# A change to a kernel

A Trainium2 kernel in raw Bass. Each change is traced through the code before it is run; then its result is given, and at the end why.

## The inputs

From the reference program:

~~~python
D_MODEL = 1024
BATCH = 1
SEQ = 256
DEPTH = 2
DEC_BATCH = 8
DEC_SEQ = 1
PAST_LEN = 2048
PAGE_SIZE = 128
A_HEADS = 6
A_NOPE = 64
A_ROPE = 32
A_VDIM = 64
Q_LORA = 256
KV_LORA = 128
ATTN_QBLOCK = 128
B_HEADS = 6
B_HDIM = 64
DIL_PATTERNS = ((128, 1), (512, 4), (2048, 16))
B_MAX_WINDOW = 2048
C_CH = 256
C_WIDTH = 31
A_WIDTH = A_HEADS * A_VDIM
B_WIDTH = B_HEADS * B_HDIM
MIX_WIDTH = A_WIDTH + B_WIDTH + C_CH
IN_COLS = Q_LORA + KV_LORA + A_ROPE + 3 * B_WIDTH + 2 * C_CH
PEER_HEADS = 8
N_KEYS = 128
N_EXPERTS = N_KEYS * N_KEYS
PEER_KDIM = 256
PEER_TOPK = 16
PEER_BLOCK = 128
ROPE_THETA = 10000.0
EPS = 1e-6
NEG_INF = -1e30
kernel_name = "hymba_mla_dilated_conformer_peer_step"
~~~

The reference program's inputs, by name, type and shape:

~~~text
x_prompt: float32 [1, 256, 1024]
x_sample: float32 [8, 1, 1024]
cache_kv_latent: float32 [2, 160, 128, 128]
cache_k_rope: float32 [2, 160, 128, 32]
state_win_k: float32 [2, 8, 2048, 6, 64]
state_win_v: float32 [2, 8, 2048, 6, 64]
state_conv: float32 [2, 8, 30, 256]
page_table: int32 [8, 16]
norm_mix: float32 [2, 1024]
w_in: float32 [2, 1024, 2080]
q_norm: float32 [2, 256]
w_uq: float32 [2, 256, 576]
kv_norm: float32 [2, 128]
w_ukv: float32 [2, 128, 768]
conv_w: float32 [2, 31, 256]
conv_b: float32 [2, 256]
conv_ln_g: float32 [2, 256]
conv_ln_b: float32 [2, 256]
w_out: float32 [2, 1024, 1024]
norm_ffn: float32 [2, 1024]
peer_wq: float32 [2, 1024, 2048]
peer_subkeys: float32 [2, 8, 2, 128, 128]
peer_u: float32 [2, 16384, 1024]
peer_v: float32 [2, 16384, 1024]
norm_final: float32 [1024]
~~~

## The kernel

This version passes the check below. Parts that the changes do not touch are left out, as marked.

~~~python
from contextlib import ExitStack
import numpy as np
import concourse.bass as bass
from concourse import mybir
F32 = mybir.dt.float32
F32R = mybir.dt.float32r
I32 = mybir.dt.int32
U32 = mybir.dt.uint32
ALU = mybir.AluOpType
ACT = mybir.ActivationFunctionType
AX = mybir.AxisListType.X
P = 128
D = 1024
KD = D // P
SEQ, NB = 256, 8
# ... lines 16 to 20 left out
NH = 6
HP = NH // 2
NOPE, ROPE, LAT = 64, 32, 128
HD = 64
# ... lines 25 to 29 left out
UQ = NH * (NOPE + ROPE)
SA, SB = float((NOPE + ROPE) ** -0.5), float(HD ** -0.5)
PH, NK, TOPK = 8, 128, 16
NSUB = 2 * PH
EPS = 1e-6
NEG = -1e30
DIL = (1, 4, 16)
UN = 4
JH = NK // 2
GG = 4
NGRP = SEQ // GG
# ... lines 41 to 47 stand in the diff
    jobs += [(("z", c, t), "A") for c in range(5) for t in range(3)]
    jobs += [(("cqT", 0), "A"), (("cqT", 1), "A"), (("ckvT",), "A"), (("krT",), "A"), (("ukT",), "A")]
    jobs += [(("q", t, n), "A") for t in range(3) for n in range(2)]
    jobs += [(("qbT", g), "V") for g in range(HP)] + [(("kbT", g), "V") for g in range(HP)]
    jobs += [(("qnT", g), "A") for g in range(HP)] + [(("qrT", g), "A") for g in range(2)] + [(("qrS",), "A")]
    jobs += [(("qlT", h), "V") for h in range(NH)]
    jobs += [(("va", t), "A") for t in range(2)]
    jobs += [(("cw",), "A"), (("sc", 0), "A"), (("sc", 1), "A"), (("gT", 0), "V"), (("gT", 1), "V")]
    jobs += [(("ext",), "V")]
# ... lines 57 to 78 stand in the diff
            jobs += [(("owT",), "V"), (("wT",), "V")]
        if s == WINDOW_STEP[2] + 3:
            jobs += [(("olT",), "V")]
    jobs += [(("mT", g), "A") for g in range(2 * HP)]
    jobs += [(("os",), "V")]
    jobs += [(("yt", t), "A") for t in range(3)]
    jobs += [(("ycT", c), "V") for c in range(2)]
    jobs += [(("xo", c, t), "VVA"[t]) for c in range(2) for t in range(3)]
    jobs += [(("fT", k), "VA"[k % 2]) for k in range(KD)]
    jobs += [(("skT", g), "A") for g in range(4)]
    for g in range(4):
        jobs += [(("pq", n), "A") for n in range(4 * g, 4 * g + 4)]
        if g:
            jobs += [(("s", t, g - 1), "A") for t in (2, 0, 1)]
    jobs += [(("s", t, 3), "A") for t in (2, 0, 1)]
    jobs += [(("slot", 0), "A"), (("pT",), "A"), (("pr",), "V"), (("slot", 1), "A")]
    jobs += [(("hB", 0), "A"), (("hB", 1), "A"), (("gy",), "A")]
    return jobs
JOBS = job_plan()
NUM = {name: n for n, (name, _) in enumerate(JOBS)}
# ... lines 99 to 101 left out
READ = {}
for _n, (_name, _who) in enumerate(JOBS):
    READ[_name] = (_who, sum(w == _who for _, w in JOBS[:_n + 1]))
def program(nc, A, C, outs):
    (y_p, y_s, lat_p, kr_p, wk_p, wv_p, cv_p, lat_s, kr_s, wk_s, wv_s, cv_s) = outs
    with ExitStack() as ctx:
# ... lines 108 to 110 left out
        def sem(name):
            s = ctx.enter_context(nc.semaphore(name))
            layer_sems.append(s)
            return s
        X = sb("X", [P, 3, D])
# ... lines 116 to 122 left out
        nmx = sb("nmx", [P, 2 * NH, 2])
# ... lines 124 to 140 left out
        big = sb("big", [P, BIG + TAIL])
        O_HT, O_HP, O_SLOT = 8192, 8192 + KD * T, 8192 + KD * T + 4096
        with nc.sbuf_tensor("region", [P, O_SLOT + 3 * T], F32) as region:
# ... lines 144 to 183 left out
        kvg = cut(LAT)
        past = cut(4 * NPG * LAT).rearrange("p (b g c) -> p b g c", b=4, g=NPG)
# ... lines 186 to 189 left out
        cbias = cut(384)
        mbias = cut(384)
        prob = slotT[:, :, :].rearrange("p s t -> p (s t)")[:, 0:768].rearrange("p (s c) -> p s c", s=2)
# ... lines 193 to 215 left out
        rT = cut(512).rearrange("p (g k) -> p g k", g=4)
        PPs = cut(2 * 512).rearrange("p (s c k) -> p s c k", s=2, c=4)
# ... lines 218 to 224 left out
        cT = region[:, O_HT:O_HT + 2048].rearrange("p (g k) -> p g k", g=4)
# ... lines 226 to 231 left out
        olr = dead[:, 0:NB * LAT].rearrange("p (b c) -> p b c", b=NB)
        owS = Pm[:, 0:384]
        owS2 = PPs.rearrange("p s c k -> p (s c k)")[:, 0:384]
# ... lines 235 to 281 left out
        product = sem("product")
        moved_v = sem("moved_by_vector")
        moved_a = sem("moved_by_scalar")
# ... lines 285 to 302 left out
        nmx_ready = sem("negmax_ready")
# ... lines 304 to 376 left out
        def wait_moved(eng, *name):
            who, n = READ[name]
            eng.wait_ge(moved[who], n)
        def bank(*name):
            return ps[:, BANK[NUM[name]]]
        def arrive(eng, *name):
            eng.wait_ge(product, NUM[name] + 1)
# ... lines 384 to 396 left out
        WCH = ([("w_in", c0, n) for c0, n in ZCH] + [("w_out", 512 * c, 512) for c in range(2)]
# ... lines 398 to 405 left out
        def _(sp):
# ... lines 407 to 411 left out
            with nc.allow_non_contiguous_dma(reason="page numbers to the partitions that load them, 4 KB once"):
                for g in range(P // 8):
                    sp.dma_start(pages[8 * g:8 * g + 8, :],
                                 A["page_table"].rearrange("b g -> g b")[g:g + 1, :].to_broadcast([8, NB])).then_inc(consts_ld, 16)
            for t, (t0, n) in enumerate(TOK[:2]):
                sp.dma_start(X[:, t, :], A["x_prompt"][0, t0:t0 + n, :]).then_inc(consts_ld, 16)
            sp.dma_start(X[0:NB, 2, :], A["x_sample"].rearrange("b s d -> (b s) d")).then_inc(consts_ld, 16)
            sp.wait_ge(consts_ld, 16 * 24)
            with sp.Fori(0, DEPTH) as l:
                def load_w(n):
                    if n in (5, 6):
                        sp.wait_ge(product, NUM["ol", 2 * n - 5] + 1)
                    elif n >= 2:
                        sp.wait_ge(product, W_LAST[n - 2])
                    name, c0, k = WCH[n]
# ... lines 427 to 440 left out
                sp.dma_start(kvg, A["kv_norm"][bass.ds(l, 1)].to_broadcast([P, LAT])).then_inc(small_ld, 16)
# ... lines 442 to 457 left out
                def load_vw(b):
                    if b >= 2:
                        sp.wait_ge(product, NUM["ol", (1152 * (b - 1) - 1) // 2048] + 1)
# ... lines 461 to 482 left out
                sp.wait_ge(product, W_LAST[6])
# ... lines 484 to 491 left out
                sp.wait_ge(product, W_LAST[9])
# ... lines 493 to 520 left out
            sp.dma_start(gfin, A["norm_final"].rearrange("(o d) -> o d", o=1).to_broadcast([P, D])).then_inc(f_gld, 16)
# ... lines 522 to 527 left out
        def _(pool):
            pool.memset(ones[:, :], 1.0)
            pool.memset(stat[:, :], 1.0).then_inc(ones_set, 1)
            with pool.Fori(0, DEPTH) as l:
# ... lines 532 to 537 left out
                def load_past(b, name, done):
                    row = bass.IndirectOffsetOnAxis(ap=pidx[:, b:b + 1].bitcast(U32), axis=0)
                    dst = past_of[b] if name == "cache_kv_latent" else pastr[:, b % 4]
                    pool.indirect_dma_start(dst.rearrange("p g c -> p (g c)"), None,
                                            A[name].rearrange("l n (s t) c -> (l n s) (t c)", s=8), row).then_inc(done, 16)
# ... lines 543 to 556 left out
                put(O(lat_s, l)[:, 0, :], z[0:NB, 2, CKV:CKV + LAT])
                put(O(kr_s, l)[:, 0, :], z[0:NB, 2, KR:KR + ROPE])
                pool.wait_ge(product, W_LAST[4])
# ... lines 560 to 575 left out
                wait_moved(pool, "rT", 3)
# ... lines 577 to 589 left out
                def gather(name, b, done):
                    row = bass.IndirectOffsetOnAxis(ap=eidx[:, b:b + 1].bitcast(U32), axis=0)
                    pool.indirect_dma_start(gath[b % 2], None, A[name].rearrange("l e d -> (l e) d"), row).then_inc(done, 16)
# ... lines 593 to 606 left out
        def _(pe):
            def begin(*name):
                n = NUM[name]
# ... lines 610 to 612 left out
            def turn(*name, parts):
                o = begin(*name)
                for src, rows, cols, c0 in parts:
                    mm = pe.transpose(o[0:cols, c0:c0 + rows], src, ident[0:rows, 0:rows])
                mm.then_inc(product, 1)
            def dense(name, parts, n_out, cols, conv=False):
# ... lines 619 to 623 left out
                mm.then_inc(product, 1)
            def dense_few(name, parts, n_out, cols):
# ... lines 626 to 631 left out
                mm.then_inc(product, 1)
            def tokens(src, c0, n=128):
                return [(src[0:m, t, c0:c0 + n], m, n, t0) for t, (t0, m) in enumerate(TOK)]
            pe.wait_ge(consts_ld, 16 * 24)
            pe.wait_ge(ones_set, 1)
            with pe.Fori(0, DEPTH) as l:
# ... lines 638 to 642 left out
                for c, (c0, n) in enumerate(ZCH):
# ... lines 644 to 685 left out
                def scores(u):
                    o = begin("S", u)
                    h = u % NH
                    for i, c0 in ((0, 0), (1, 128)):
                        K = 128 * (i + 1)
                        qs = slice(128 * i, 128 * i + 128)
                        if u < NH:
                            r0 = 32 * (h % 4)
                            pe.matmul(o[:, c0:c0 + K], qlT[:, h, qs], ckvT[:, 0:K], start=True, stop=False)
                            mm = pe.matmul(o[:, c0:c0 + K], qrT[r0:r0 + 32, h // 4, qs], krT[r0:r0 + 32, 0:K], start=False, stop=True)
                        else:
                            r0 = 64 * (h % 2)
                            mm = pe.matmul(o[:, c0:c0 + K], qbT[r0:r0 + 64, h // 2, qs], kbT[r0:r0 + 64, h // 2, 0:K], start=True, stop=True)
                    mm.then_inc(product, 1)
                def turn_probs(u):
# ... lines 701 to 704 left out
                    turn("PT", u, parts=[(prob[:, u % 2, 128 * i:128 * i + 128], 128, 128, 128 * i) for i in range(3)])
                def mix_values(u):
# ... lines 707 to 712 left out
                    pe.matmul(o[:, 64:128], pt[:, 256:384], v[1], start=False, stop=True).then_inc(product, 1)
                def turn_past(b):
                    if b == 0:
                        pe.wait_ge(past_ld, l * (16 * NB) + 16 * NB)
                    if b == 4:
                        pe.wait_ge(pastb_ld, l * (16 * 4) + 16 * 4)
                    for g in range(4):
                        turn("cT", b, g, parts=[(past_of[b][:, 4 * g + i, :], 128, 128, 128 * i) for i in range(4)])
                    if b == 4:
                        pe.wait_ge(pastr_ld, l * (16 * 4) + 16 * 4)
                    turn("rT", b, parts=[(pastr[:, b % 4, 4 * g:4 * g + 4, :].rearrange("p g c -> p (g c)"), 128, 128, 128 * g) for g in range(4)])
                def score_past(b):
                    wait_moved(pe, "rT", b)
                    o = begin("SC", b)
                    for g in range(4):
                        pe.matmul(o[32 * g:32 * g + 32, :], qlS[:, b, :], cT[:, g, :], start=True, stop=False, skip_group_check=True)
                    for i in range(4):
                        for g in range(4):
                            mm = pe.matmul(o[32 * g:32 * g + NH, 128 * i:128 * i + 128], qrB[:, b, i, :], rT[:, g, :],
                                           start=False, stop=True, skip_group_check=True)
                    mm.then_inc(product, 1)
                def turn_past_probs(b):
                    pe.wait_ge(lexp_ready, b + 1)
                    turn("PP", b, parts=[(Pm[:, 128 * i:128 * i + 128], 128, 128, 128 * i) for i in range(4)])
                def mix_past(b):
                    wait_moved(pe, "PP", b)
                    o = begin("ol", b)
                    for i in range(4):
                        for g in range(4):
                            mm = pe.matmul(o[32 * g:32 * g + 32, 0:LAT], PPs[:, b % 2, i, 32 * g:32 * g + 32], past_of[b][:, 4 * g + i, :],
                                           start=(i == 0), stop=(i == 3), skip_group_check=True)
                    mm.then_inc(product, 1)
                def mix_window(n):
# ... lines 746 to 752 left out
                                pe.wait_ge(vw_ld[b], 48)
                            val = z[0:NB, 2, VB:VB + 384] if d == 3 else vw_of[b][:, d, :]
                            pe.matmul(o[32 * g:32 * g + NH, 0:384], STw[0:rows, b, d, :], val, start=False, stop=False, skip_group_check=True)
                        for g in range(4):
                            mm = pe.matmul(o[32 * g:32 * g + NH, 384:386], STw[0:rows, 4 * n + g, d, :], ones[0:rows, 0:2],
                                           start=False, stop=(d == 3), skip_group_check=True)
                    mm.then_inc(product, 1)
                pe.wait_ge(spread_set, 1)
                o = begin("ext")
                pe.matmul(o[0:NB, 0:48], ckvT[:, SEQ:T], qlS[:, :, 0:NH], start=True, stop=False)
                pe.matmul(o[0:NB, 0:48], krT[0:32, SEQ:T], qrB[0:32, :, 0, :], start=False, stop=True).then_inc(product, 1)
# ... lines 764 to 790 stand in the diff
                        mix_window(0)
                        mix_window(1)
                    if s == WINDOW_STEP[2] + 2:
                        wait_moved(pe, "ow", 1)
                        o = begin("owT")
                        for h in range(NH):
                            r0 = 64 * (h % 2)
                            for n, src in enumerate((owS, owS2)):
                                c0 = NB * (h // 2) + 4 * n
                                mm = pe.matmul(o[r0:r0 + 64, c0:c0 + 4], src[:, 64 * h:64 * h + 64],
                                               ident.rearrange("p (g h) -> p h g", g=4)[:, h, :], start=True, stop=True, skip_group_check=True)
                        mm.then_inc(product, 1)
                        pe.wait_ge(wout_ready, 1)
                        turn("wT", parts=[(ein[:, 0:4, :].rearrange("p g h -> p (g h)"), NB, 128, 0)])
                    if s == WINDOW_STEP[2] + 3:
                        pe.wait_ge(wsel_ready, 1)
                        o = begin("olT")
                        pe.matmul(o[:, 0:48], z[0:NB, 2, CKV:CKV + LAT], wnew.rearrange("p b h -> p (b h)"), start=True, stop=False, skip_group_check=True)
                        for b in range(NB):
                            mm = pe.matmul(o[:, NH * b:NH * b + NH], olr[:, b, :], wsel[:, b, :], start=False, stop=True, skip_group_check=True)
                        mm.then_inc(product, 1)
                wait_moved(pe, "O", 2 * NH - 1)
                for g in range(2 * HP):
                    turn("mT", g, parts=[(oAB[:, t, 128 * g:128 * g + 128], 128, 128, 128 * t) for t in range(2)])
                wait_moved(pe, "olT")
                o = begin("os")
                for h in range(NH):
                    r0 = 64 * (h % 2)
                    mm = pe.matmul(o[r0:r0 + 64, NB * (h // 2):NB * (h // 2) + NB], wuv[:, HD * h:HD * h + HD], olT[:, :, h],
                                   start=True, stop=True, skip_group_check=True)
                mm.then_inc(product, 1)
# ... lines 822 to 845 left out
                for g in range(5):
# ... lines 847 to 851 left out
                    if g:
                        wait_moved(pe, "pq", 4 * g - 1)
                        for t in (2, 0, 1):
# ... lines 855 to 859 left out
                            mm.then_inc(product, 1)
# ... lines 861 to 926 left out
                for j in range(NK):
                    y_of(j)
                    if j == HB_TILE:
# ... lines 930 to 932 left out
                        for half in range(2):
# ... lines 934 to 937 left out
                            mm.then_inc(product, 1)
                    b = (j - GY_TILE) // STEP
                    if 0 <= b < NB and b % 2 and j == GY_TILE + STEP * b:
# ... lines 941 to 950 left out
                        mm.then_inc(product if b == NB - 1 else gy_used, 1)
                pe.wait_ge(product, len(JOBS))
                layer_end(pe, 0)
        @block.scalar
        def _(act):
            def read(*name):
                who, n = READ[name]
                seen[0] += 1
                assert who == "A" and n == seen[0], name
                return arrive(act, *name)
# ... lines 961 to 963 left out
            with act.Fori(0, DEPTH) as l:
# ... lines 965 to 970 left out
                for k in range(1, KD, 2):
                    o = read("hT", k)
                    act.activation(hT[:, k, :], o[:, 0:T], ACT.Copy, scale=g_mix[:, k:k + 1]).then_inc(moved_a, 1)
                act.wait_ge(small_ld, 16 * 9)
                act.wait_ge(pad_set, 2)
                for c, (c0, n) in enumerate(ZCH):
                    for t, (t0, m) in enumerate(TOK):
                        o = read("z", c, t)
                        if t == 2:
                            for g in range(4):
                                cols = slice(n // 4 * g, n // 4 * (g + 1))
                                dst = z[0:m, t, c0 + n // 4 * g:c0 + n // 4 * (g + 1)]
                                if c == 4 and g >= 2:
                                    e = act.activation(dst, o[32 * g:32 * g + m, cols], ACT.Sigmoid)
                                else:
                                    e = act.copy(dst, o[32 * g:32 * g + m, cols])
                            e.then_inc(moved_a, 1)
                        elif c < 4:
                            act.copy(z[0:m, t, c0:c0 + n], o[0:m, 0:n]).then_inc(moved_a, 1)
                        else:
                            act.copy(z[0:m, t, GA:GA + CC], o[0:m, 0:CC])
                            act.activation(z[0:m, t, GB:GB + CC], o[0:m, CC:2 * CC], ACT.Sigmoid).then_inc(moved_a, 1)
                    if c == 1:
                        roots((4,), slice(3, 9))
                for k in range(2):
                    o = read("cqT", k)
                    act.activation(cqT[:, k, :], o[:, 0:T], ACT.Copy, scale=g_q[:, k:k + 1]).then_inc(moved_a, 1)
                o = read("ckvT")
                act.copy(ckvT, o[:, 0:T]).then_inc(moved_a, 1)
                o = read("krT")
                act.copy(krT, o[:, 0:T]).then_inc(moved_a, 1)
                o = read("ukT")
                act.copy(ukT.rearrange("p g c -> p (g c)"), o[:, 0:384]).then_inc(moved_a, 1)
                for t, (t0, m) in enumerate(TOK):
                    for n in range(2):
# ... lines 1006 to 1009 left out
                        act.copy(qn, oh[:, :, 0:NOPE])
                        act.copy(qr, oh[:, :, NOPE:]).then_inc(moved_a, 1)
                for g in range(HP):
                    o = read("qnT", g)
                    act.copy(qnT[:, g, :], o[:, 0:T]).then_inc(moved_a, 1)
                o = read("qrT", 0)
                act.copy(qrT[:, 0, :], o[:, 0:T]).then_inc(moved_a, 1)
                o = read("qrT", 1)
                act.copy(qrT[0:64, 1, :], o[0:64, 0:T]).then_inc(moved_a, 1)
                o = read("qrS")
                for i in range(4):
                    e = act.copy(qrB[32 * i:32 * i + 32, :, i, :], o[32 * i:32 * i + 32, 0:48].rearrange("p (h b) -> p b h", h=NH))
                e.then_inc(moved_a, 1)
                for t in range(2):
                    o = read("va", t)
                    act.copy(va[:, t, :], o[:, 0:384]).then_inc(moved_a, 1)
                o = read("cw")
                act.copy(cwT.rearrange("p c j -> p (c j)"), o[:, 0:2 * CW]).then_inc(moved_a, 1)
                for c in range(2):
# ... lines 1029 to 1041 stand in the diff
                        for i, c0 in ((0, 0), (1, 128)):
                            pr_ = prob[:, s % 2, c0:c0 + 128 * (i + 1)]
                            e = act.activation(pr_, pr_, ACT.Exp, bias=nmx[:, s, i:i + 1], scale=SA if s < NH else SB,
                                               accum_out=den[:, s, i:i + 1] if s < NH else None)
                        e.then_inc(exp_ready, 1)
# ... lines 1047 to 1054 stand in the diff
                            act.wait_ge(product, NUM["PP", b - 1] + 1)
# ... lines 1056 to 1072 stand in the diff
                        for n, dst in enumerate((owS, owS2)):
                            o = read("ow", n)
                            act.wait_ge(wden_ready, n + 1)
                            act.activation(dst, o[:, 0:384], ACT.Copy, scale=rdw[:, n:n + 1]).then_inc(moved_a, 1)
                for g in range(2 * HP):
                    o = read("mT", g)
                    act.copy(mixT[:, g, 0:SEQ], o[:, 0:SEQ]).then_inc(moved_a, 1)
                for t, (t0, m) in enumerate(TOK):
                    o = read("yt", t)
                    act.copy(yt[0:m, t, :], o[0:m, 0:CC]).then_inc(moved_a, 1)
                roots((5,), slice(9, 12))
# ... lines 1084 to 1086 left out
                for c in range(2):
                    o = read("xo", c, 2)
                    for g in range(4):
                        e = act.copy(xoS[:, 512 * c + 128 * g:512 * c + 128 * g + 128], o[32 * g:32 * g + NB, 128 * g:128 * g + 128])
                    e.then_inc(moved_a, 1)
                roots((8,), slice(0, 3))
                for k in range(1, KD, 2):
                    o = read("fT", k)
                    act.activation(hT[:, k, :], o[:, 0:T], ACT.Copy, scale=g_ffn[:, k:k + 1]).then_inc(moved_a, 1)
                for g in range(4):
                    o = read("skT", g)
                    act.copy(skT[:, 4 * g:4 * g + 4, :].rearrange("p n c -> p (n c)"), o[:, 0:512]).then_inc(moved_a, 1)
                wait_moved(act, "fT", KD - 2)
                wait_moved(act, "fT", KD - 1)
                act.copy(hS, hT[:, :, SEQ:T])
                act.copy(hp[0], hT[:, :, 0:SEQ]).then_inc(h_high, 1)
                for g in range(5):
                    if g < 4:
                        for n in range(4 * g, 4 * g + 4):
                            o = read("pq", n)
                            act.copy(pqT[:, n, :], o[:, 0:T]).then_inc(moved_a, 1)
                    if g:
                        for t in (2, 0, 1):
                            t0, m = TOK[t]
                            o = read("s", t, g - 1)
                            act.copy(sc[0:m, t, 4 * g - 4:4 * g, :].rearrange("p n c -> p (n c)"), o[0:m, 0:512]).then_inc(moved_a, 1)
                def slots(t):
                    t0, m = TOK[t]
                    o = read("slot", t)
                    act.copy(slotT[:, :, t0:t0 + m], o[:, 0:384].rearrange("p (s c) -> p s c", s=3)[:, :, 0:m]).then_inc(moved_a, 1)
                def turned_high(j):
                    for half in range(2):
                        act.wait_ge(turned, 2 * j + half + 1)
                        act.copy(uT[j % 2][0][:, 512 * half:512 * half + 512], ps[:, 2 * (j % 2) + half, :]).then_inc(uT_high, 1)
# ... lines 1121 to 1132 left out
                for j in range(NK):
# ... lines 1134 to 1150 left out
                    if j == PT_TILE:
                        o = read("pT")
                        act.copy(pselT, o[0:TOPK, 0:3 * 64]).then_inc(moved_a, 1)
                    if j in SLOT_TILE.values():
# ... lines 1155 to 1157 left out
                        act.copy(slotT[:, :, t0:t0 + m], o[:, 0:384].rearrange("p (s c) -> p s c", s=3)[:, :, 0:m]).then_inc(moved_a, 1)
# ... lines 1159 to 1161 left out
                    if j >= JH:
                        g = j - JH
                        act.wait_ge(g_prod, g + 1)
                        if g < NGRP - 1:
                            act.copy(G[:, 1, GG * g:GG * g + GG, g + 1:JH],
# ... lines 1167 to 1169 left out
                def v_parts(j):
                    act.wait_ge(row_ld[j % UN], 16 * (NK // UN + j // UN + 1))
                    for half in range(2):
# ... lines 1173 to 1175 left out
                        act.copy(vp[j % 2][0][:, h], rows_t[j % UN][:, h]).then_inc(v_high, 1)
                def w_parts(j):
                    if j >= UN:
                        act.wait_ge(y_prod, 2 * (j - UN) + 2)
                    act.copy(wp[j % UN][0], G[:, j // JH, :, j % JH]).then_inc(w_high, 1)
# ... lines 1181 to 1186 left out
                for j in range(NK):
# ... lines 1188 to 1190 left out
                    if j == HB_TILE:
                        for half in range(2):
                            o = read("hB", half)
                            act.copy(hB[:, 512 * half:512 * half + 512], o[:, 0:512]).then_inc(moved_a, 1)
# ... lines 1195 to 1197 left out
                    if j == GY_TILE + STEP * NB:
                        o = read("gy")
                        for g in range(4):
                            e = act.copy(gyS[:, g, :], o[32 * g:32 * g + NB, 0:512])
                        e.then_inc(moved_a, 1)
# ... lines 1203 to 1208 left out
        def _(dve):
            steps, seen, last_tap = [0], [0], [0, 0]
            def step(ins):
                steps[0] += 1
                ins.then_inc(vstep, 1)
                return steps[0]
            def settle():
                dve.wait_ge(vstep, steps[0])
            def read(*name):
                who, n = READ[name]
                seen[0] += 1
                assert who == "V" and n == seen[0], name
                return arrive(dve, *name)
            def squares(dst, done):
                for t, (t0, m) in enumerate(TOK):
                    dve.tensor_tensor_reduce(dst[0:m, t, :], X[0:m, t, :], X[0:m, t, :], 1.0 / D, EPS, ALU.mult, ALU.add,
                                             stat[0:m, t:t + 1]).then_inc(done, 1)
            def rotate(x1, x2, cos, sin, ta, tb):
# ... lines 1227 to 1233 left out
                return dve.tensor_tensor(x2, x2, ta, ALU.add)
# ... lines 1235 to 1237 left out
            dve.tensor_reduce(hsel[:, 0:32], ident.rearrange("p (g h) -> p h g", g=4), AX, ALU.add).then_inc(hsel_set, 1)
            dve.wait_ge(hsel_set, 1)
            dve.tensor_reduce(hsel[:, 32:33], hsel[:, NH:32], AX, ALU.add)
            dve.tensor_scalar(pidx[:, :], pages[:, :], 8.0, sub[:, 0:1], ALU.mult, ALU.add).then_inc(rows_ready, 1)
            with dve.Fori(0, DEPTH) as l:
# ... lines 1243 to 1252 left out
                for k in range(0, KD, 2):
                    o = read("hT", k)
                    dve.tensor_scalar(hT[:, k, :], o[:, 0:T], g_mix[:, k:k + 1], None, ALU.mult).then_inc(moved_v, 1)
# ... lines 1256 to 1258 left out
                for i, (c0, n) in enumerate(((CQ, QL), (CKV, LAT))):
                    for t in range(3):
                        zz = z[:, t, c0:c0 + n]
                        step(dve.tensor_tensor_reduce(junk[:, 0:n], zz, zz, 1.0 / n, EPS, ALU.mult, ALU.add, stat[:, 3 + 3 * i + t:4 + 3 * i + t]))
# ... lines 1263 to 1267 left out
                cq, ckv = z[:, :, CQ:CQ + QL], z[:, :, CKV:CKV + LAT]
                dve.tensor_tensor(cq, cq, stat[:, 3:6].unsqueeze(2).to_broadcast([P, 3, QL]), ALU.mult).then_inc(lat_ready, 1)
                step(dve.tensor_tensor(ckv, ckv, stat[:, 6:9].unsqueeze(2).to_broadcast([P, 3, LAT]), ALU.mult))
                settle()
                step(dve.tensor_tensor(ckv, ckv, kvg.unsqueeze(1).to_broadcast([P, 3, LAT]), ALU.mult))
# ... lines 1273 to 1300 left out
                for g in range(HP):
                    o = read("qbT", g)
                    dve.tensor_copy(qbT[:, g, :], o[:, 0:T]).then_inc(moved_v, 1)
                for g in range(HP):
                    o = read("kbT", g)
                    dve.tensor_copy(kbT[:, g, :], o[:, 0:T]).then_inc(moved_v, 1)
                for h in range(NH):
                    o = read("qlT", h)
                    dve.tensor_copy(qlT[:, h, :], o[:, 0:T]).then_inc(moved_v, 1)
                settle()
                dve.wait_ge(moved_v, READ["qlT", NH - 1][1])
                dve.wait_ge(product, NUM["qrS",] + 1)
# ... lines 1313 to 1317 left out
                for c in range(2):
                    o = read("gT", c)
                    step(dve.tensor_copy(gT[:, c, CW - 1:CW - 1 + SEQ], o[:, 0:SEQ]))
                    dve.tensor_copy(gsT[:, c, :, CW - 1], o[:, SEQ:T]).then_inc(moved_v, 1)
# ... lines 1322 to 1324 left out
                def tap(n):
                    j, c = n // 2, n % 2
                    y, x, w = yT[:, c, 0:SEQ], gT[:, c, j:j + SEQ], cwT[:, c, j:j + 1]
                    if j == 0:
                        last_tap[c] = step(dve.tensor_scalar(y, x, w, g_cb[:, c:c + 1], ALU.mult, ALU.add))
                    else:
                        dve.wait_ge(vstep, last_tap[c])
                        last_tap[c] = step(dve.scalar_tensor_tensor(y, x, w, y, ALU.mult, ALU.add))
                def past_max(b):
                    o = arrive(dve, "SC", b)
                    step(dve.tensor_reduce(mxs[:, b:b + 1], o[:, 0:512], AX, ALU.max))
                    settle()
                    dve.tensor_scalar(nms[:, b:b + 1], mxs[:, b:b + 1], -SA, None, ALU.mult).then_inc(nms_ready, 1)
                def window_scores(b):
# ... lines 1339 to 1341 left out
                    dve.tensor_tensor(kpr2, kw[:, 2, :], o[:, 0:384], ALU.mult).then_inc(moved_v, 1)
                    settle()
                    step(dve.tensor_reduce(STw[:, b, 0:2, :], kprod.rearrange("p d (h c) -> p d h c", h=NH), AX, ALU.add))
                    wait_moved(dve, "qbc", b)
                    step(dve.tensor_reduce(STw[:, b, 2, :], kpr2.rearrange("p (h c) -> p h c", h=NH), AX, ALU.add))
                    settle()
                def window_new():
                    step(dve.tensor_tensor(kprod[0:NB, 0, :], z[0:NB, 2, QB:QB + 384], z[0:NB, 2, KB:KB + 384], ALU.mult))
                    settle()
                    step(dve.tensor_reduce(kprod[0:NB, 1, 0:NH], kprod[0:NB, 0, :].rearrange("p (h c) -> p h c", h=NH), AX, ALU.add))
                    step(dve.tensor_scalar(kpr2[0:NB, 0:NB], ident[0:NB, 0:NB], -1.0, -NEG, ALU.add, ALU.mult))
                    settle()
                    step(dve.tensor_tensor(STw[0:NB, :, 3, :], kprod[0:NB, 1, 0:NH].unsqueeze(1).to_broadcast([NB, NB, NH]),
                                           kpr2[0:NB, 0:NB].unsqueeze(2).to_broadcast([NB, NB, NH]), ALU.add))
                    settle()
                    dve.tensor_reduce(smx.rearrange("p (b h) -> p b h", b=NB), STw.rearrange("p b g h -> p b h g"), AX, ALU.max).then_inc(smx_ready, 1)
                def window_diag():
                    o = read("mx")
                    dve.tensor_reduce(smc[0:48, 0:1], o[0:48, 0:128], AX, ALU.max).then_inc(moved_v, 1)
                    wait_moved(dve, "mx")
                    dve.tensor_scalar(sdg[0:48, :], ident[0:48, 0:48], smc[0:48, 0:1], None, ALU.mult).then_inc(sdg_ready, 1)
                def window_less_max():
                    o = read("mb")
# ... lines 1365 to 1368 left out
                    e.then_inc(moved_v, 1)
# ... lines 1370 to 1373 left out
                def part_logits():
                    o = read("md")
                    dve.wait_ge(lexp_ready, NB)
                    step(dve.tensor_reduce(mall, o[0:NB, 0:128].rearrange("p (g h) -> p h g", g=4), AX, ALU.max))
# ... lines 1378 to 1386 left out
                    dve.tensor_tensor(pd, ein[:, 0:4, :], o[0:NB, 128:256].rearrange("p (g h) -> p g h", g=4), ALU.mult).then_inc(moved_v, 1)
                    wait_moved(dve, "md")
                    step(dve.tensor_reduce(rD, pd.rearrange("p g h -> p h g"), AX, ALU.add))
                    settle()
                    step(dve.tensor_tensor(rD, rD, ein[:, 4, :], ALU.add))
# ... lines 1392 to 1398 left out
                def window_sums(n):
                    o = arrive(dve, "ow", n)
                    step(dve.tensor_tensor(rdw[:, n:n + 1], o[:, 384:385], hsel[:, 32:33], ALU.add))
                    settle()
                    dve.reciprocal(rdw[:, n:n + 1], rdw[:, n:n + 1]).then_inc(wden_ready, 1)
                def window_out():
                    o = read("owT")
                    dve.tensor_copy(mixT[:, 3:6, SEQ:T], o[:, 0:24].rearrange("p (g b) -> p g b", g=3)).then_inc(moved_v, 1)
                def part_weights():
                    o = read("wT")
                    dve.tensor_tensor(wsel, hsel[:, 0:NH].unsqueeze(1).to_broadcast([P, NB, NH]),
                                      o[:, 0:NB].unsqueeze(2).to_broadcast([P, NB, NH]), ALU.mult).then_inc(moved_v, 1)
                    wait_moved(dve, "wT")
                    dve.nop().then_inc(wsel_ready, 1)
                o = read("ext")
                dve.tensor_tensor(extT, o[0:NB, 0:48].rearrange("p (b h) -> p b h", b=NB),
                                  ident[0:NB, 0:NB].unsqueeze(2).to_broadcast([NB, NB, NH]), ALU.mult).then_inc(moved_v, 1)
                wait_moved(dve, "ext")
# ... lines 1417 to 1430 stand in the diff
                        for i, c0 in ((0, 0), (1, 128)):
                            c1 = c0 + 128 * (i + 1)
                            e = dve.tensor_tensor_reduce(prob[:, u % 2, c0:c1], prob[:, u % 2, c0:c1], cnt[:, c0:c1], 1.0, 0.0,
                                                         ALU.mult, ALU.add, den[:, u, i:i + 1])
# ... lines 1435 to 1442 stand in the diff
                        window_new()
                    for n in range(5):
                        k = next(taps, None)
                        if k is not None:
                            tap(k)
                    u = s - 2
                    if u >= 0:
                        if u < NH:
                            dve.wait_ge(exp_ready, u + 1)
                        else:
                            dve.wait_ge(cnt_ready, u - NH + 1)
                        step(dve.reciprocal(rden[:, u, :], den[:, u, :]))
                        o = read("O", u)
                        settle()
                        dve.tensor_tensor(oAB[:, :, 64 * u:64 * u + 64], o[:, 0:128].rearrange("p (t c) -> p t c", t=2),
                                          rden[:, u, :].unsqueeze(2).to_broadcast([P, 2, 64]), ALU.mult).then_inc(moved_v, 1)
                    if s == WINDOW_STEP[0]:
                        window_diag()
                    if s == WINDOW_STEP[1]:
# ... lines 1462 to 1467 stand in the diff
                        window_sums(1)
                    if s == WINDOW_STEP[2] + 2:
                        window_out()
                        part_weights()
                    if s == WINDOW_STEP[2] + 3:
                        o = read("olT")
                        dve.tensor_copy(olT.rearrange("p b h -> p (b h)"), o[:, 0:48]).then_inc(moved_v, 1)
                for k in taps:
                    tap(k)
                o = read("os")
                dve.tensor_copy(mixT[:, 0:3, SEQ:T], o[:, 0:24].rearrange("p (g b) -> p g b", g=3)).then_inc(moved_v, 1)
                dve.wait_ge(product, NUM["mT", 2 * HP - 1] + 1)
                for c in range(2):
# ... lines 1481 to 1483 left out
                    step(dve.tensor_reduce(yT[:, c, SEQ:T], t1, AX, ALU.add))
                    settle()
                    step(dve.tensor_scalar(yT[:, c, SEQ:T], yT[:, c, SEQ:T], g_cb[:, c:c + 1], None, ALU.add))
                settle()
                dve.nop().then_inc(y_ready, 1)
                for t, (t0, m) in enumerate(TOK):
# ... lines 1490 to 1494 left out
                    step(dve.tensor_scalar(stat[0:m, 9 + t:10 + t], bnst[0:m, t, 7:8], EPS, None, ALU.add))
# ... lines 1496 to 1503 left out
                for c in range(2):
                    o = read("ycT", c)
                    dve.wait_ge(sig_ready, c + 1)
                    step(dve.tensor_scalar(ycs[:, 2, :], o[:, 0:T], g_lg[:, c:c + 1], g_lb[:, c:c + 1], ALU.mult, ALU.add))
                    settle()
                    dve.tensor_tensor(mixT[:, 6 + c, :], ycs[:, 2, :], ycs[:, c, :], ALU.mult).then_inc(moved_v, 1)
                    wait_moved(dve, "ycT", c)
                for c in range(2):
                    for t in range(2):
                        o = read("xo", c, t)
                        xs = X[:, t, 512 * c:512 * c + 512]
                        dve.tensor_tensor(xs, xs, o[:, 0:512], ALU.add).then_inc(moved_v, 1)
                wait_moved(dve, "xo", 1, 2)
                step(dve.tensor_tensor(X[0:NB, 2, :], X[0:NB, 2, :], xoS, ALU.add))
# ... lines 1518 to 1521 left out
                for k in range(0, KD, 2):
                    o = read("fT", k)
                    dve.tensor_scalar(hT[:, k, :], o[:, 0:T], g_ffn[:, k:k + 1], None, ALU.mult).then_inc(moved_v, 1)
# ... lines 1525 to 1540 left out
                def chosen(dst, ci_, ab, abf, hot_, tf, m, heads):
# ... lines 1542 to 1549 left out
                    for s in range(2):
                        for half in range(2):
# ... lines 1552 to 1562 left out
                            step(dve.tensor_reduce(dst(s)[:, n * half:n * half + n], flat, AX, ALU.add))
# ... lines 1564 to 1567 left out
                def sample_gates():
                    dve.wait_ge(tq_ready, 1)
                    dve.wait_ge(p1_ready, 1)
                    step(dve.tensor_tensor(pcand, tpk[0:64, 0, :].unsqueeze(2).to_broadcast([64, TOPK, TOPK]),
                                           tq[:, 0, :].unsqueeze(1).to_broadcast([64, TOPK, TOPK]), ALU.add))
# ... lines 1573 to 1580 left out
                    step(dve.tensor_reduce(psum2[:, 0:1], psel[:, 2, :], AX, ALU.add))
# ... lines 1582 to 1586 left out
                def second(t):
                    tv = top[:, t, :, :].rearrange("p (h s) k -> p h s k", s=2)
                    tf = topf[:, t, :, :].rearrange("p (h s) k -> p h s k", s=2)
                    for h in range(0, PH, 4):
                        step(dve.tensor_tensor(cand[:, h:h + 4].rearrange("p h (a b) -> p h a b", a=TOPK),
                                               tv[:, h:h + 4, 0, :].unsqueeze(3).to_broadcast([P, 4, TOPK, TOPK]),
                                               tv[:, h:h + 4, 1, :].unsqueeze(2).to_broadcast([P, 4, TOPK, TOPK]), ALU.add))
# ... lines 1594 to 1603 left out
                    step(dve.tensor_reduce(hsum[:, 0, :], gt, AX, ALU.add))
# ... lines 1605 to 1661 left out
                for j in range(NK):
# ... lines 1663 to 1677 left out
                    if j == PR_TILE:
                        o = read("pr")
                        dve.tensor_tensor(prm, o[:, 0:192].rearrange("p (n b) -> p n b", b=NB),
                                          bmask[:, :].unsqueeze(1).to_broadcast([P, 3 * PH, NB]), ALU.mult).then_inc(moved_v, 1)
# ... lines 1682 to 1686 left out
                        dve.tensor_scalar(eidx[:, :], efl[:, :], eoff[:, 0:1], None, ALU.add).then_inc(e_ready, 1)
# ... lines 1688 to 1706 left out
                for j in range(NK):
# ... lines 1708 to 1711 left out
                    if 0 <= r < NB and j == GZ_TILE + STEP * r:
                        wait_moved(dve, "hB", 1)
                        dve.wait_ge(erow_u_ld[r], l * 16 + 16)
                        dve.tensor_tensor_reduce(gath[r % 2], gath[r % 2], hB, 1.0, 0.0, ALU.mult, ALU.add, efl[:, r:r + 1]).then_inc(gz_ready, 1)
# ... lines 1716 to 1732 left out
                dve.tensor_scalar(pidx[:, :], pidx[:, :], float(n_rows), None, ALU.add).then_inc(rows_ready, 1)
# ... lines 1734 to 1770 left out
def kernel(**inputs):
# ... lines 1772 to 1774 left out
    arrays, A, C = {}, {}, {}
    for name, a in inputs.items():
        a = np.ascontiguousarray(a)
        arrays[f"in_{name}"] = a
        A[name] = nc.dram_tensor(f"in_{name}", a.shape, mybir.dt.from_np(a.dtype), kind="ExternalInput").ap()
    for name, a in constants().items():
        arrays[f"const_{name}"] = a
        C[name] = nc.dram_tensor(f"const_{name}", a.shape, F32, kind="ExternalInput").ap()
# ... lines 1783 to 1786 left out
~~~

## The check

Each version is built for the chip and then run in the instruction-level simulator with its race detector on. The run must end, and the outputs must be finite and agree with the reference within bounds. A version can fail by a data race, a semaphore race, a deadlock, NaN or inf, wrong values, a read of memory that it has not written, or a refusal by the build. The simulator fills memory that was never written with NaN and refuses most reads of bytes that still belong to an earlier tile. The race detector takes semaphore waits and drains, with what follows from them, as order. Queue order serves between TensorE's matmuls and transposes, except in the row-tile case below; on another engine it does not order a compute instruction's write after an earlier compute instruction's read, whatever the distance. It also counts as data races, when nothing orders them, two engines on one PSUM bank and 32-partition quadrant, reads included; two matmuls from different row tiles of one tiling mode into one bank and quadrant; and two Pool instructions in which different Q7 cores both read or both write the same 16 partitions, the cores being counted from each operand's start partition. A wait on an engine's compute instruction covers its earlier compute instructions. Most reads of SBUF or PSUM bytes last written under another tensor's name are refused, padding included.

## Change 1, to the kernel above

~~~diff
--- before.py
+++ after.py
@@ -41,7 +41,9 @@
 EXP_TILE = (21, 49, 31)
 SLOT_TILE = {0: 28, 1: 57}
 PT_TILE, PR_TILE = 39, 41
+PAST_STEP = (0, 1, 2, 3, 5, 6, 8, 9)
 WINDOW_STEP = (8, 9, 10)
+PART_STEP = 11
 HB_TILE, GZ_TILE, GY_TILE, STEP = 1, 6, 44, 4
 def job_plan():
     jobs = [(("hT", k), "VA"[k % 2]) for k in range(KD)]
@@ -57,22 +59,25 @@
     for s in range(2 * NH + 2):
         if s < 2 * NH:
             jobs.append((("S", s), "V"))
-        if s < NB:
-            jobs += [(("cT", s, g), "A") for g in range(4)] + [(("rT", s), "A")]
+        if s in PAST_STEP:
+            b = PAST_STEP.index(s)
+            jobs += [(("cT", b, g), "A") for g in range(4)] + [(("rT", b), "A")]
         if 1 <= s <= 2 * NH:
             jobs.append((("PT", s - 1), "A"))
-        if 1 <= s <= NB:
-            jobs.append((("SC", s - 1), "A"))
+        if s - 1 in PAST_STEP:
+            jobs.append((("SC", PAST_STEP.index(s - 1)), "A"))
         if s < NB:
             jobs.append((("qbc", s), "V"))
         if s >= 2:
             jobs.append((("O", s - 2), "V"))
-        if 2 <= s < NB + 2:
-            jobs.append((("PP", s - 2), "A"))
-        if 3 <= s < NB + 3:
-            jobs.append((("ol", s - 3), "A"))
-        if s in WINDOW_STEP:
-            jobs += [((("mx",), "V"), (("mb",), "V"), (("md",), "V"))[WINDOW_STEP.index(s)]]
+        if s - 2 in PAST_STEP:
+            jobs.append((("PP", PAST_STEP.index(s - 2)), "A"))
+        if s - 3 in PAST_STEP:
+            jobs.append((("ol", PAST_STEP.index(s - 3)), "A"))
+        if s in WINDOW_STEP[0:2]:
+            jobs += [((("mx",), "V"), (("mb",), "V"))[WINDOW_STEP.index(s)]]
+        if s == PART_STEP:
+            jobs += [(("md",), "V")]
         if s == WINDOW_STEP[2] + 1:
             jobs += [(("ow", 0), "A"), (("ow", 1), "A")]
         if s == WINDOW_STEP[2] + 2:
@@ -764,27 +769,27 @@
                 for s in range(2 * NH + 2):
                     if s < 2 * NH:
                         scores(s)
-                    if s < NB:
-                        turn_past(s)
+                    if s in PAST_STEP:
+                        turn_past(PAST_STEP.index(s))
                     if 1 <= s <= 2 * NH:
                         turn_probs(s - 1)
-                    if 1 <= s <= NB:
-                        score_past(s - 1)
+                    if s - 1 in PAST_STEP:
+                        score_past(PAST_STEP.index(s - 1))
                     if s < NB:
                         dense(("qbc", s), [(ident[0:NB, s:s + 1].to_broadcast([NB, P]), z[0:NB, 2, QB:QB + 384])], 128, 384)
                     if s >= 2:
                         mix_values(s - 2)
-                    if 2 <= s < NB + 2:
-                        turn_past_probs(s - 2)
-                    if 3 <= s < NB + 3:
-                        mix_past(s - 3)
+                    if s - 2 in PAST_STEP:
+                        turn_past_probs(PAST_STEP.index(s - 2))
+                    if s - 3 in PAST_STEP:
+                        mix_past(PAST_STEP.index(s - 3))
                     if s == WINDOW_STEP[0]:
                         pe.wait_ge(smx_ready, 1)
                         turn("mx", parts=[(smx, 128, 48, 0)])
                     if s == WINDOW_STEP[1]:
                         pe.wait_ge(sdg_ready, 1)
                         dense(("mb",), [(ones[0:48, :], sdg[0:48, :])], 128, 48)
-                    if s == WINDOW_STEP[2]:
+                    if s == PART_STEP:
                         turn("md", parts=[(mxs, 128, NB, 0), (dens, 128, NB, 128)])
                     if s == WINDOW_STEP[2] + 1:
                         pe.wait_ge(stw_ready, 1)
@@ -1029,13 +1034,14 @@
                     o = read("sc", c)
                     act.copy(gsT[:, c, :, 0:CW - 1], o[:, 0:240].rearrange("p (b j) -> p b j", b=NB)).then_inc(moved_a, 1)
                 for s in range(2 * NH + 2):
-                    if s < NB:
+                    if s in PAST_STEP:
+                        b = PAST_STEP.index(s)
                         for g in range(4):
-                            o = read("cT", s, g)
-                            if s >= 1 and g == 0:
-                                act.wait_ge(product, NUM["SC", s - 1] + 1)
+                            o = read("cT", b, g)
+                            if b >= 1 and g == 0:
+                                act.wait_ge(product, NUM["SC", b - 1] + 1)
                             act.copy(cT[:, g, :], o[:, 0:512]).then_inc(moved_a, 1)
-                        o = read("rT", s)
+                        o = read("rT", b)
                         act.copy(rT.rearrange("p g k -> p (g k)"), o[:, 0:512]).then_inc(moved_a, 1)
                     if s < 2 * NH:
                         act.wait_ge(nmx_ready, s + 1)
@@ -1047,8 +1053,8 @@
                     if 1 <= s <= 2 * NH:
                         o = read("PT", s - 1)
                         act.copy(probT[:, (s - 1) % 2, :], o[:, 0:384]).then_inc(moved_a, 1)
-                    if 1 <= s <= NB:
-                        b = s - 1
+                    if s - 1 in PAST_STEP:
+                        b = PAST_STEP.index(s - 1)
                         o = read("SC", b)
                         act.wait_ge(nms_ready, b + 1)
                         if b >= 1:
@@ -1056,17 +1062,19 @@
                         act.activation(Pm, o[:, 0:512], ACT.Exp, bias=nms[:, b:b + 1], scale=SA, accum_out=dens[:, b:b + 1]).then_inc(moved_a, 1)
                         act.wait_ge(moved_a, READ["SC", b][1])
                         act.nop().then_inc(lexp_ready, 1)
-                    if 2 <= s < NB + 2:
-                        o = read("PP", s - 2)
-                        act.copy(PPs[:, s % 2, :, :].rearrange("p c k -> p (c k)"), o[:, 0:512]).then_inc(moved_a, 1)
-                    if 3 <= s < NB + 3:
-                        o = read("ol", s - 3)
-                        act.copy(olr[:, s - 3, :], o[:, 0:LAT]).then_inc(moved_a, 1)
+                    if s - 2 in PAST_STEP:
+                        b = PAST_STEP.index(s - 2)
+                        o = read("PP", b)
+                        act.copy(PPs[:, b % 2, :, :].rearrange("p c k -> p (c k)"), o[:, 0:512]).then_inc(moved_a, 1)
+                    if s - 3 in PAST_STEP:
+                        b = PAST_STEP.index(s - 3)
+                        o = read("ol", b)
+                        act.copy(olr[:, b, :], o[:, 0:LAT]).then_inc(moved_a, 1)
                     if s == WINDOW_STEP[1]:
                         wait_moved(act, "mb")
                         flat = STw.rearrange("p b g h -> p (b g h)")
                         act.activation(flat, flat, ACT.Exp, scale=SB).then_inc(sexp_ready, 1)
-                    if s == WINDOW_STEP[2]:
+                    if s == PART_STEP:
                         act.wait_ge(ein_ready, 1)
                         act.activation(ein, ein, ACT.Exp, scale=SA).then_inc(eexp_ready, 1)
                     if s == WINDOW_STEP[2] + 1:
@@ -1417,14 +1425,6 @@
                 step(dve.tensor_reduce(snew, extT.rearrange("p b h -> p h b"), AX, ALU.add))
                 taps = iter(range(2 * CW))
                 for s in range(2 * NH + 2):
-                    if s < 2 * NH:
-                        o = read("S", s)
-                        dve.tensor_tensor(prob[:, s % 2, :], o[:, 0:384], mbias if s < NH else cbias, ALU.add).then_inc(moved_v, 1)
-                        wait_moved(dve, "S", s)
-                        for i, c0 in ((0, 0), (1, 128)):
-                            step(dve.tensor_reduce(nmx[:, s, i:i + 1], prob[:, s % 2, c0:c0 + 128 * (i + 1)], AX, ALU.max))
-                        settle()
-                        dve.tensor_scalar(nmx[:, s, :], nmx[:, s, :], -SA if s < NH else -SB, None, ALU.mult).then_inc(nmx_ready, 1)
                     u = s - 1
                     if NH <= u < 2 * NH:
                         dve.wait_ge(exp_ready, u + 1)
@@ -1435,8 +1435,16 @@
                             if i == 0:
                                 step(e)
                         e.then_inc(cnt_ready, 1)
-                    if 1 <= s <= NB:
-                        past_max(s - 1)
+                    if s < 2 * NH:
+                        o = read("S", s)
+                        dve.tensor_tensor(prob[:, s % 2, :], o[:, 0:384], mbias if s < NH else cbias, ALU.add).then_inc(moved_v, 1)
+                        wait_moved(dve, "S", s)
+                        for i, c0 in ((0, 0), (1, 128)):
+                            step(dve.tensor_reduce(nmx[:, s, i:i + 1], prob[:, s % 2, c0:c0 + 128 * (i + 1)], AX, ALU.max))
+                        settle()
+                        dve.tensor_scalar(nmx[:, s, :], nmx[:, s, :], -SA if s < NH else -SB, None, ALU.mult).then_inc(nmx_ready, 1)
+                    if s - 1 in PAST_STEP:
+                        past_max(PAST_STEP.index(s - 1))
                     if s < NB:
                         window_scores(s)
                     if s == NB - 1:
@@ -1462,6 +1470,7 @@
                         window_less_max()
                     if s == WINDOW_STEP[2]:
                         window_probs()
+                    if s == PART_STEP:
                         part_logits()
                     if s == WINDOW_STEP[2] + 1:
                         window_sums(0)
~~~

### Trace

1. Hunks in order.
 - Constants: `PAST_STEP = (0, 1, 2, 3, 5, 6, 8, 9)` and `PART_STEP = 11`.
 - `job_plan`: cT/rT/SC/PP/ol jobs move to `PAST_STEP[b]` +0, +0, +1, +2, +3, and md moves from step 10 to 11. This alters NUM, READ and BANK.
 - TensorE loop: the same moves.
 - ScalarE loop: the same moves, with b as the index for cT, rT, Pm, PPs and olr, and the `ein` exponential at step 11.
 - VectorE loop: the count block goes ahead of the S block, `past_max` is remapped, and `part_logits` moves to 11.

2. Do the read counts still match the asserts?
 - ScalarE jobs within a step run cT, rT, PT, SC, PP, ol, ow, and its code reads in that order.
 - At step 11 the jobs are PT(10), PP(7) (9+2), ol(6) (8+3), ow 0, ow 1. The code reads the same.
 - At step 12 they are PT(11), ol(7).
 - VectorE at step 11 takes S(11), O(9), md, then `arrive` on ow, which is uncounted.
 - The asserts hold.

3. Does the moved count block on VectorE stall or race?
 - At s=7, u=6, it waits `exp_ready` 7. ScalarE gives that in its step 6 after `nmx_ready` 7, which came from VectorE step 6.
 - ScalarE step 6 first reads cT(5) and waits for SC(4). That is `score_past(4)` in TensorE step 6, after `turn_probs(5)`. For u=5 that needs only softmax work done at step 5.
 - At s=9, cT(7) waits SC(6) in TensorE step 9, behind `turn_probs(8)`. That needs count 8, now first in VectorE step 9, which needs exponential 8 from ScalarE step 8. No cycle.
 - S(s) writes `prob[:, s % 2, :]`, last read by PT(s-2), which precedes S(s) among the jobs. `arrive(dve, "S", s)` covers that.

4. Trips of cT and rT.
 - b=0 at s=0 has no wait, as `b >= 1` excludes it.
 - b=4 at s=5 waits `NUM["SC", 3] + 1`, produced in step 4.
 - b=7 at s=9 waits SC(6) in the same step; step 3 showed TensorE reaches it.
 - SC(b) itself follows `wait_moved(pe, "rT", b)`. rT is last in ScalarE's group, so it covers the four cT copies.

5. Pm and PPs.
 - SC(b) writes Pm after `NUM["PP", b - 1] + 1`, so the old reader is covered.
 - PP(b) writes slot `b % 2`, and the reader uses `PPs[:, b % 2, ...]`.
 - The slot's former reader ol(b-2) ran at `PAST_STEP[b-2] + 3`, no later than one step before PP(b). ScalarE has read it already, so its product wait covers the reuse.

6. Aliases at step 11: `owS = Pm[:, 0:384]`, and `owS2` is the first 384 columns of PPs, inside slot 0 (512 columns).
 - Pm's last reader is PP(7), TensorE step 11, before ow 0. `read("ow", 0)` covers it.
 - PPs slot 0's last reader is ol(6), also step 11 before ow.
 - ol(7), in step 12, reads slot 1, which owS2 does not touch. The later ol is harmless here.

7. md reads `mxs` and `dens` with no wait of its own. TensorE step 11 first runs `turn_past_probs(7)` with `pe.wait_ge(lexp_ready, 8)`. The nop behind that increment follows a wait on the SC(7) exponential, which followed `nms_ready` 8. Both operands are ordered. `part_logits` then waits `lexp_ready` NB, reached in ScalarE step 10. The `ein` exponential in ScalarE step 11 precedes the ow reads, so ein_ready and eexp_ready do not wait on each other.

8. Loads tied to ol.
 - `load_vw(7)` needs ol(3), since (1152*6-1)//2048 = 3; that is step 6, before the window mixing at step 11.
 - `load_w(6)` needs ol(7), now step 12, behind the window mixing. Whether that load is queued ahead of the window loads stands in lines left out, so no finding is taken from it.

9. Who covers olr before olT?
 - ScalarE writes `olr[:, b, :]` at the ol read. For b=7 that is now step 12, after the two ow copies of step 11.
 - Formerly ol(7) was at step 10, before ow, so TensorE's `wait_moved(pe, "ow", 1)` at step 12 covered it. Now READ["ow", 1] is the smaller ScalarE count: PT(11) and ol(7) come after it.
 - olT at step 13 reads `olr[:, b, :]` for b up to 7, with only `pe.wait_ge(wsel_ready, 1)` printed.

10. Can another wait close it?
 - `wsel_ready` comes from VectorE after wT in step 12. wT needs owT, `wout_ready` and older work; window_out and part_weights wait on no ScalarE work after ow.
 - VectorE's last ScalarE semaphores are `exp_ready` 12 and `eexp_ready`, both from ScalarE step 11.
 - The O(11) multiplication at step 13 can need at most PT(11), which precedes ol(7) on ScalarE. A wait on PT(11) says nothing of the later copy.
 - Product counts show that ol(7) left the array, not that ScalarE copied it.
 - The remaining candidate is bank reuse inside `begin("olT")`. From ol(7) the jobs are owT, wT, O(11), olT: olT is four jobs later. With PSUM's eight banks taken in turn, the former occupant lies before ol(7), so that wait does not cover it. The BANK rule is in left-out lines, so this stays a small uncertainty.
 - The Trainium skill's overview page says the engines run in parallel and synchronise only through semaphores, so program position gives no order here.

11. Does a later wait help? `wait_moved(pe, "O", 2 * NH - 1)` follows olT and counts VectorE moves. The mT reuse waits come after the read too. Neither closes it.

12. Weighing: counts, buffer slots and md's operands close. The open place is ScalarE's copy into `olr[:, 7, :]` against TensorE's read of it in olT, because the ow wait no longer follows the last ol copy. The forecast is a data race on that SBUF range, met in the first layer on any schedule, unless the unseen bank order happens to cover it.

Verdict before the run: it fails with a data race (chance of passing: 13 in 100).

### Result

The version failed with a data race.

~~~text
RaceCondition: Single-core race (core 0)
READ(big) without proper synchronization with prior op WRITE(big) which is Activation instruction #173, but this READ is only synchronized with Activation instructions through #172.
Prior Instruction I-10697 : ACT TensorCopy wait:S[product]>=172 out=[dt.float32@big_set+7904:[[33872, 128], [1, 128]]] in=[dt.float32@ps_set+1536:[[4096, 128], [1, 128]]]  update:S[moved_by_scalar]++1
Current Instruction I-2494 :  PE Matmult out=[dt.float32@ps_set+3626:[[4096, 128], [1, 6]]] in=[dt.float32@big_set+30290:[[33872, 128], [1, 6]], dt.float32@big_set+7904:[[33872, 128], [1, 128]]] start_tensor_calc=False stop_tensor_calc=True tile_size=(128, 128) tile_position=(0, 0)  update:S[product]++1
~~~

## Trying a fix

Step 9 found this fault. Activation instruction #173 is the `ol` 7 copy into `big_set+7904`, `olr[:, 7, :]`. Matmult I-2494 reads it for `olT`; its output 3626 is 7 × 512 + 42, so b is 7. TensorE's order stops at #172. `olT` needs the `ol` 7 move count.

~~~diff
--- before.py
+++ after.py
@@ -810,4 +810,5 @@
                     if s == WINDOW_STEP[2] + 3:
                         pe.wait_ge(wsel_ready, 1)
+                        wait_moved(pe, "ol", NB - 1)
                         o = begin("olT")
                         pe.matmul(o[:, 0:48], z[0:NB, 2, CKV:CKV + LAT], wnew.rearrange("p b h -> p (b h)"), start=True, stop=False, skip_group_check=True)
~~~

The wait names the last `olr` copy, and its count covers the earlier ones. ScalarE makes that copy in step 12 from a product TensorE has already issued, and nothing before it needs `olT`, so no cycle arises. No job, count or buffer changes. The remaining risk is a second race or a load order in left-out lines, such as the later `load_w(6)`, which the first fault may have hidden. Chance of passing: 88 in 100.

The patched version passed the check.

The run confirms that the one wait closes the race and that the schedule completes; the patched version was not run on a chip. The patch cures the fault and keeps the whole change. It stands before `begin("olT")`, so it also holds back the first matmul, which reads `z` and `wnew` and not `olr`. Placed just before `for b in range(NB):`, the wait would leave that overlap; no run tested this.

## Why change 1 failed

A read must be ordered after the write, as the message asks. Before the change, `wait_moved(pe, "ow", 1)` covered the `ol` 7 copy, because a wait on an engine's compute instruction covers its earlier compute instructions. A chip could read what `olr[:, 7, :]` held before the copy: the Trainium skill's overview page says engines run in parallel and synchronise only through semaphores.

The trace in hindsight. Steps 9 and 10 decided it, and they hold: the `ow` count no longer includes the last `ol` copy, and no other printed wait supplies it.

Step 10 left bank reuse open because the rule stands in left-out lines. The result settles it: the copy reads offset 1536, bank 3 at 512 floats a bank, while `olT` writes in bank 7, so the bank's reuse gave no order. Step 8's doubt about the load queue is settled in that the patched version, with the same schedule, completed.

To carry over. When a job moves later in a shared engine order, list each wait on another job's count that had covered its write by coming after it, and check that every reader is still ordered after that write, by a count that includes it or by another chain of waits.
